# Interleaved first-head projections, in-place second-norm sums, and staggered buffer reloads in the hybrid attention, retention and FFN block

A Trainium2 kernel in Tile, reviewed for correctness before it was run.

## The reference

~~~python
import math
import jax, jax.numpy as jnp
from jax import lax
import numpy as np
D_MODEL = 1024
BATCH = 1
SEQ = 1024
DEPTH = 1
MIX_WIDTH = D_MODEL
DIFF_WIDTH = MIX_WIDTH // 2
RET_WIDTH = MIX_WIDTH - DIFF_WIDTH
N_DIFF_HEADS = 4
DIFF_HEAD_DIM = DIFF_WIDTH // N_DIFF_HEADS // 2
DIFF_V_DIM = 2 * DIFF_HEAD_DIM
N_RET_HEADS = 4
RET_HEAD_DIM = RET_WIDTH // N_RET_HEADS
D_FF = 4 * D_MODEL
Q_BLOCK = 128
RET_CHUNK = 128
NORM_EPS = 1e-5
IN_WIDTH = 3 * DIFF_WIDTH + 4 * RET_WIDTH
kernel_name = "hybrid_diffattn_retention_block"
def rms_norm(x, g, eps=NORM_EPS):
    xf = x.astype(jnp.float32)
    y = xf * lax.rsqrt(jnp.mean(xf * xf, axis=-1, keepdims=True) + eps)
    return (y * g.astype(jnp.float32)).astype(x.dtype)
def alibi_slopes(n_heads):
    return jnp.exp2(-8.0 * jnp.arange(1, n_heads + 1, dtype=jnp.float32) / n_heads)
def diff_attention(q, k, v, lam):
    b, s = q.shape[0], q.shape[1]
    nb = s // Q_BLOCK
    scale = DIFF_HEAD_DIM ** -0.5
    slopes = alibi_slopes(N_DIFF_HEADS)
    kpos = jnp.arange(s, dtype=jnp.float32)
    qb = (q * scale).reshape(b, nb, Q_BLOCK, N_DIFF_HEADS, 2, DIFF_HEAD_DIM)
    qb = qb.transpose(1, 0, 3, 4, 2, 5)
    kt = k.transpose(0, 2, 3, 1, 4)
    vt = v.transpose(0, 2, 1, 3)
    def block(args):
        bi, qblk = args
        qpos = (bi * Q_BLOCK + jnp.arange(Q_BLOCK)).astype(jnp.float32)
        dist = qpos[:, None] - kpos[None, :]
        bias = jnp.where(dist >= 0, -slopes[:, None, None] * dist, -jnp.inf)
        scores = jnp.einsum('bhmqd,bhmkd->bhmqk', qblk, kt) + bias[None, :, None]
        p = jax.nn.softmax(scores, axis=-1)
        a = p[:, :, 0] - lam * p[:, :, 1]
        return jnp.einsum('bhqk,bhkv->bhqv', a, vt)
    out = lax.map(block, (jnp.arange(nb), qb))
    return out.transpose(1, 0, 3, 2, 4).reshape(b, s, N_DIFF_HEADS, DIFF_V_DIM)
def retention_chunkwise(q, k, v):
    b, s = q.shape[0], q.shape[1]
    C = RET_CHUNK
    nc = s // C
    log_g = jnp.log1p(-jnp.exp2(-5.0 - jnp.arange(N_RET_HEADS, dtype=jnp.float32)))
    i = jnp.arange(C, dtype=jnp.float32)
    rel = i[:, None] - i[None, :]
    d_intra = jnp.where(rel >= 0, jnp.exp(log_g[:, None, None] * jnp.maximum(rel, 0.0)), 0.0)
    q_decay = jnp.exp(log_g[:, None] * (i + 1.0))[None, :, :, None]
    k_decay = jnp.exp(log_g[:, None] * (C - 1.0 - i))[None, :, :, None]
    chunk_decay = jnp.exp(log_g * C)[None, :, None, None]
    k = k * (RET_HEAD_DIM ** -0.5)
    def to_chunks(t):
        return t.reshape(b, nc, C, N_RET_HEADS, t.shape[-1]).transpose(1, 0, 3, 2, 4)
    def step(state, inp):
        qc, kc, vc = inp
        intra = jnp.einsum('bhqd,bhkd->bhqk', qc, kc) * d_intra[None]
        o = (jnp.einsum('bhqk,bhkv->bhqv', intra, vc)
             + jnp.einsum('bhqd,bhdv->bhqv', qc, state) * q_decay)
        state = state * chunk_decay + jnp.einsum('bhkd,bhkv->bhdv', kc * k_decay, vc)
        return state, o
    state0 = jnp.zeros((b, N_RET_HEADS, RET_HEAD_DIM, RET_HEAD_DIM), jnp.float32)
    _, o = lax.scan(step, state0, (to_chunks(q), to_chunks(k), to_chunks(v)))
    return o.transpose(1, 0, 3, 2, 4).reshape(b, s, N_RET_HEADS, RET_HEAD_DIM)
def setup_inputs(seed: int = 0) -> dict:
    key = jax.random.key(seed)
    ks = jax.random.split(key, 16)
    f32 = jnp.float32
    def nrm(k, shape, scale):
        return jax.random.normal(k, shape, f32) * scale
    return {
        "x": nrm(ks[0], (BATCH, SEQ, D_MODEL), 1.0),
        "norm1_g": 1.0 + nrm(ks[1], (DEPTH, D_MODEL), 0.02),
        "w_in": nrm(ks[2], (DEPTH, D_MODEL, IN_WIDTH), D_MODEL ** -0.5),
        "lambda_q1": nrm(ks[3], (DEPTH, DIFF_HEAD_DIM), 0.1),
        "lambda_k1": nrm(ks[4], (DEPTH, DIFF_HEAD_DIM), 0.1),
        "lambda_q2": nrm(ks[5], (DEPTH, DIFF_HEAD_DIM), 0.1),
        "lambda_k2": nrm(ks[6], (DEPTH, DIFF_HEAD_DIM), 0.1),
        "diff_norm_g": 1.0 + nrm(ks[7], (DEPTH, DIFF_V_DIM), 0.02),
        "ret_norm_g": 1.0 + nrm(ks[8], (DEPTH, RET_WIDTH), 0.02),
        "w_out": nrm(ks[9], (DEPTH, MIX_WIDTH, D_MODEL), MIX_WIDTH ** -0.5),
        "norm2_g": 1.0 + nrm(ks[10], (DEPTH, D_MODEL), 0.02),
        "w_up": nrm(ks[11], (DEPTH, D_MODEL, D_FF), D_MODEL ** -0.5),
        "w_down": nrm(ks[12], (DEPTH, D_FF, D_MODEL), D_FF ** -0.5),
        "final_norm_g": 1.0 + nrm(ks[13], (D_MODEL,), 0.02),
    }
def reference(x, norm1_g, w_in, lambda_q1, lambda_k1, lambda_q2, lambda_k2,
              diff_norm_g, ret_norm_g, w_out, norm2_g, w_up, w_down, final_norm_g):
    b, s = x.shape[0], x.shape[1]
    f32 = jnp.float32
    splits = [DIFF_WIDTH, 2 * DIFF_WIDTH, 3 * DIFF_WIDTH,
              3 * DIFF_WIDTH + RET_WIDTH, 3 * DIFF_WIDTH + 2 * RET_WIDTH,
              3 * DIFF_WIDTH + 3 * RET_WIDTH]
    for l in range(DEPTH):
        lambda_init = 0.8 - 0.6 * math.exp(-0.3 * l)
        h = rms_norm(x, norm1_g[l])
        proj = jnp.einsum('bsd,de->bse', h, w_in[l]).astype(f32)
        dq, dk, dv, rq, rk, rv, rg = jnp.split(proj, splits, axis=-1)
        lam = (jnp.exp(jnp.sum(lambda_q1[l].astype(f32) * lambda_k1[l].astype(f32)))
               - jnp.exp(jnp.sum(lambda_q2[l].astype(f32) * lambda_k2[l].astype(f32)))
               + lambda_init)
        dq = dq.reshape(b, s, N_DIFF_HEADS, 2, DIFF_HEAD_DIM)
        dk = dk.reshape(b, s, N_DIFF_HEADS, 2, DIFF_HEAD_DIM)
        dv = dv.reshape(b, s, N_DIFF_HEADS, DIFF_V_DIM)
        a_out = diff_attention(dq, dk, dv, lam)
        a_out = rms_norm(a_out, diff_norm_g[l]) * (1.0 - lambda_init)
        a_out = a_out.reshape(b, s, DIFF_WIDTH)
        rq = rq.reshape(b, s, N_RET_HEADS, RET_HEAD_DIM)
        rk = rk.reshape(b, s, N_RET_HEADS, RET_HEAD_DIM)
        rv = rv.reshape(b, s, N_RET_HEADS, RET_HEAD_DIM)
        r_out = retention_chunkwise(rq, rk, rv)
        r_out = rms_norm(r_out, ret_norm_g[l].reshape(N_RET_HEADS, RET_HEAD_DIM))
        r_out = r_out.reshape(b, s, RET_WIDTH) * jax.nn.silu(rg)
        mix = jnp.concatenate([a_out, r_out], axis=-1).astype(x.dtype)
        x = x + jnp.einsum('bse,ed->bsd', mix, w_out[l])
        h2 = rms_norm(x, norm2_g[l])
        up = jnp.square(jax.nn.relu(jnp.einsum('bsd,df->bsf', h2, w_up[l])))
        x = x + jnp.einsum('bsf,fd->bsd', up, w_down[l])
    return rms_norm(x, final_norm_g)
_first_inputs = setup_inputs
def setup_inputs(seed=0):
    import zlib
    import numpy as np
    out = dict(_first_inputs(seed))
    spreads = {}
    factors = {'lambda_q1': 4.024,
     'lambda_k1': 2.917,
     'lambda_q2': 8.0,
     'diff_norm_g': 5.299,
     'ret_norm_g': 7.959,
     'norm2_g': 3.582,
     'final_norm_g': 2.733}
    for name, (base, spread) in spreads.items():
        noise = np.random.default_rng([zlib.crc32(name.encode()), seed]).standard_normal(out[name].shape)
        drawn = base * np.exp(spread * noise) if base else spread * noise
        out[name] = __import__('jax').numpy.asarray(drawn.astype(out[name].dtype))
    for name, factor in factors.items():
        out[name] = (out[name] * factor).astype(out[name].dtype)
    return out
_narrow_inputs = setup_inputs
def setup_inputs(seed=0):
    out = dict(_narrow_inputs(seed))
    wider = {'lambda_q2': 12.0, 'diff_norm_g': 3.99, 'ret_norm_g': 4.05, 'final_norm_g': 3.07}
    for name, times in wider.items():
        mean = out[name].mean()
        out[name] = (mean + times * (out[name] - mean)).astype(out[name].dtype)
    return out
_drawn_inputs = setup_inputs
def setup_inputs(seed=0):
    import zlib
    import numpy as np
    out = dict(_drawn_inputs(seed))
    spreads = {}
    factors = {'lambda_q2': 8.0}
    for name, (base, spread) in spreads.items():
        noise = np.random.default_rng([zlib.crc32(name.encode()), seed]).standard_normal(out[name].shape)
        drawn = base * np.exp(spread * noise) if base else spread * noise
        out[name] = __import__('jax').numpy.asarray(drawn.astype(out[name].dtype))
    for name, factor in factors.items():
        out[name] = (out[name] * factor).astype(out[name].dtype)
    return out
~~~

## The kernel before

This version passed the check below.

~~~python
import math
from contextlib import ExitStack
import numpy as np
import concourse.bass as bass
import concourse.tile as tile
from concourse import mybir
from concourse._compat import with_exitstack
F32 = mybir.dt.float32
F32R = mybir.dt.float32r
AF = mybir.ActivationFunctionType
ALU = mybir.AluOpType
P = 128
S = 1024
D = 1024
NB = S // P
KC = D // P
DFF = 4096
NFU = DFF // P
NH = 4
EPS = 1e-5
LAMBDA_INIT = 0.8 - 0.6 * math.exp(-0.3 * 0)
MASKED = -1.0e30
WARM = 10
SLOTS = {"x": 16, "raw": 5, "pair": 12, "m": 5, "p": 4, "tab": 2}
@with_exitstack
def hybrid_block_kernel(
    ctx: ExitStack,
    tc: tile.TileContext,
    xT: bass.AP,
    x: bass.AP,
    w_in: bass.AP,
    w_out: bass.AP,
    w_up: bass.AP,
    w_down: bass.AP,
    gains: bass.AP,
    gf: bass.AP,
    lam_vecs: bass.AP,
    consts: bass.AP,
    decay: bass.AP,
    out: bass.AP,
):
    nc = tc.nc
    PSUM = bass.MemoryType.PSUM
    const = ctx.enter_context(tc.tile_pool(name="const", bufs=1))
    small = ctx.enter_context(tc.tile_pool(name="small", bufs=3))
    dram = ctx.enter_context(tc.tile_pool(name="dram", bufs=1, space=bass.MemoryType.DRAM))
    wst = ctx.enter_context(tc.tile_pool(name="wst", bufs=1))
    big = ctx.enter_context(tc.tile_pool(name="big", bufs=1))
    psU = ctx.enter_context(tc.tile_pool(name="psU", bufs=2, space=PSUM))
    psS = ctx.enter_context(tc.tile_pool(name="psS", bufs=2, space=PSUM))
    psT = ctx.enter_context(tc.tile_pool(name="psT", bufs=2, space=PSUM))
    def f(t):
        return t.bitcast(F32)
    def slot(tag, name, shape=(P, 1024), dt=F32):
        return big.tile(list(shape), dt, tag=tag, name=name, bufs=SLOTS[tag])
    def tiny(name, n=1):
        return small.tile([P, n], F32, name=name, tag=f"t{n}", bufs=12 if n < 4 else 6)
    def bank(name):
        return psU.tile([P, 512], F32, tag="u", name=name)
    def banks(name):
        return psS.tile([P, S], F32, tag="s", name=name)
    def tbank(name):
        return psT.tile([P, 512], F32, tag="t", name=name)
    def half(i):
        return slice(i * 512, i * 512 + 512)
    def blk(i):
        return slice(i * P, i * P + P)
    def split(hi, lo, src, lo_eng=None):
        nc.scalar.activation(hi, src, AF.Copy)
        (lo_eng or nc.vector).tensor_tensor(lo, src, f(hi), op=ALU.subtract)
    def weight_tiles(name, pool=None):
        raw = wst.tile([P, 1024], F32, tag="wraw", name=f"{name}_raw", bufs=2)
        if pool is None:
            hi = wst.tile([P, 1024], F32R, tag="whi", name=f"{name}_hi", bufs=2)
            lo = wst.tile([P, 1024], F32R, tag="wlo", name=f"{name}_lo", bufs=2)
        else:
            hi, lo = (slot(pool[i], f"{name}_{i}", dt=F32R) for i in range(2))
        return raw, hi, lo
    def weight(src, name, pool=None):
        raw, hi, lo = weight_tiles(name, pool)
        dst = raw if len(src.shape) == 2 else raw.rearrange("p (a b) -> p a b", a=src.shape[1])
        nc.sync.dma_start(dst, src)
        split(hi, lo, raw, nc.gpsimd)
        return hi, lo
    def rsqrt_mean(dst, ssum, n, tmp):
        nc.vector.tensor_scalar(tmp, ssum, 1.0 / n, EPS, op0=ALU.mult, op1=ALU.add)
        nc.gpsimd.tensor_tensor(dst, tmp, nhalf[:, : dst.shape[-1]], op=ALU.pow)
    gains_sb = const.tile([P, 24], F32, name="gains_sb")
    nc.sync.dma_start(gains_sb, gains)
    g1 = gains_sb[:, 0:8]
    dng = const.tile([P, 1], F32, name="dng")
    nc.vector.tensor_scalar(dng, gains_sb[:, 8:9], 1.0 - LAMBDA_INIT, None, op0=ALU.mult)
    rng = gains_sb[:, 9:13]
    g2c = gains_sb[:, 13:21]
    ident = const.tile([P, P], F32, name="ident")
    maskM = const.tile([P, P], F32, name="maskM")
    ones = const.tile([P, P], F32, name="ones")
    nc.gpsimd.memset(ones, 1.0)
    nhalf = const.tile([P, NB], F32, name="nhalf")
    nc.gpsimd.memset(nhalf, -0.5)
    warm = tbank("warm")
    for i in range(WARM):
        nc.tensor.matmul(warm[:, blk(0)], ones, ones, start=True, stop=True)
    xg_hi = [slot("x", f"xg_hi{c}", dt=F32R) for c in range(KC)]
    xg_lo = [slot("x", f"xg_lo{c}", dt=F32R) for c in range(KC)]
    x_raw = [slot("pair", f"xTraw{c}") for c in range(KC)]
    w_units = {u: weight_tiles(f"w_in{u}") for u in (0, 4)}
    def load_x(c, lo_=0, n=S):
        cs = slice(lo_, lo_ + n)
        raw, hi, lo = x_raw[c][:, cs], xg_hi[c][:, cs], xg_lo[c][:, cs]
        nc.sync.dma_start(raw, xT[blk(c), cs])
        nc.scalar.activation(hi, raw, AF.Copy, scale=g1[:, c : c + 1])
        nc.vector.scalar_tensor_tensor(
            lo, raw, g1[:, c : c + 1], f(hi), op0=ALU.mult, op1=ALU.subtract
        )
    def load_w(u, i):
        ws_ = slice(i * 256, i * 256 + 256)
        raw, hi, lo = (t[:, ws_] for t in w_units[u])
        nc.sync.dma_start(raw, w_in[u, :, ws_])
        split(hi, lo, raw, nc.gpsimd)
    load_w(0, 0)
    load_x(0, 0, 512)
    load_w(4, 0)
    load_x(0, 512, 512)
    load_x(1)
    for i in range(1, 4):
        load_w(0, i)
        load_w(4, i)
        load_x(2 * i)
        load_x(2 * i + 1)
    w_units = {u: w_units[u][1:] for u in w_units}
    nc.sync.dma_start(ident, consts[:, 1152:1280])
    ss1 = const.tile([P, NB], F32, name="ss1")
    rstd1 = const.tile([P, NB], F32, name="rstd1")
    rstdB = slot("tab", "rstdB")
    for hf in range(2):
        for b in range(hf * 4, hf * 4 + 4):
            xb = slot("pair", f"xb{b}")
            nc.sync.dma_start(xb, x[blk(b), :])
            nc.scalar.activation(xb, xb, AF.Square, accum_out=ss1[:, b : b + 1])
        if hf == 0:
            w_units[8] = weight(w_in[8], "w_in8", ("p", "p"))
        ts = slice(hf * 4, hf * 4 + 4)
        rsqrt_mean(rstd1[:, ts], ss1[:, ts], D, tiny("ms", 4))
        diag = slot("pair", f"diag{hf}", (P, 4, P))
        for i in range(4):
            b = hf * 4 + i
            nc.vector.tensor_scalar(diag[:, i, :], ident, rstd1[:, b : b + 1], None, op0=ALU.mult)
        pb = tbank(f"rstdB_ps{hf}")
        nc.tensor.matmul(pb, ones, diag.rearrange("p a b -> p (a b)"), start=True, stop=True)
        nc.scalar.activation(rstdB[:, half(hf)], pb, AF.Copy)
    tabD = slot("tab", "tabD")
    nc.sync.dma_start(tabD, consts[:, 0:1024])
    nc.sync.dma_start(maskM, consts[:, 1024:1152])
    lv = slot("p", "lv", (P, 4, 64))
    nc.sync.dma_start(lv, lam_vecs.partition_broadcast(P))
    ld = const.tile([P, 2], F32, name="ld")
    lj = slot("p", "lj", (P, 64))
    for i in range(2):
        nc.vector.tensor_tensor_reduce(
            lj, lv[:, 2 * i, :], lv[:, 2 * i + 1, :], 1.0, 0.0, ALU.mult, ALU.add, ld[:, i : i + 1]
        )
    le = const.tile([P, 2], F32, name="le")
    nc.scalar.activation(le, ld, AF.Exp)
    neglam = const.tile([P, 1], F32, name="neglam")
    nc.vector.tensor_tensor(neglam, le[:, 1:2], le[:, 0:1], op=ALU.subtract)
    nc.vector.tensor_scalar(neglam, neglam, -LAMBDA_INIT, None, op0=ALU.add)
    def proj_matmuls(ps, w, hf, c):
        whi, wlo = w
        for a, r, first, last in (
            (whi, xg_hi, c == 0, False),
            (whi, xg_lo, False, False),
            (wlo, xg_hi, False, c == KC - 1),
        ):
            nc.tensor.matmul(ps, a[:, blk(c)], r[c][:, half(hf)], start=first, stop=last)
    def evacuate(dst, ps, tab, scale):
        if scale is None:
            nc.vector.tensor_tensor(dst, ps, tab, op=ALU.mult)
        else:
            nc.vector.scalar_tensor_tensor(dst, ps, scale, tab, op0=ALU.mult, op1=ALU.mult)
    def unit(u, dst, key, row=None, scale=None):
        w = weight(w_in[u], f"w_in{u}")
        t = slot("raw", f"proj{u}")
        tab = rstdB
        if row is not None:
            tab = t
            nc.sync.dma_start(t, decay[row : row + 1, :].partition_broadcast(P))
            nc.vector.tensor_tensor(t, t, rstdB, op=ALU.mult)
        for hf in range(2):
            ps = bank(f"pj{u}_{hf}")
            for c in range(KC):
                proj_matmuls(ps, w, hf, c)
                if c % 2 and c < KC - 1:
                    yield
            evacuate(t[:, half(hf)], ps, tab[:, half(hf)], scale)
            if hf == 1:
                dst[key] = t
            yield
    def q_scale(h):
        return 2.0 ** (8.0 * (h + 1) / NH) / 8.0
    raws = [dict() for _ in range(2 * NH)]
    def projections():
        for h in range(1, NH):
            yield from unit(h, raws[h], "q", scale=q_scale(h))
            yield from unit(4 + h, raws[h], "k")
            yield from unit(8 + h, raws[h], "v")
        for h in range(NH):
            d = raws[NH + h]
            yield from unit(16 + h, d, "k", row=4 + h)
            yield from unit(12 + h, d, "q", row=h)
            yield from unit(20 + h, d, "v")
            yield from unit(24 + h, d, "g")
    def pair(src, name):
        hi, lo = slot("pair", f"{name}_hi", dt=F32R), slot("pair", f"{name}_lo", dt=F32R)
        split(hi, lo, src)
        return hi, lo
    def to_tokens(src, hi_of, lo_of, name):
        for g in range(2):
            pt = tbank(f"{name}_tr{g}")
            for i in range(4):
                nc.tensor.transpose(pt[:, blk(i)], src[:, blk(g * 4 + i)], ident)
            p4 = pt.rearrange("p (a b) -> p a b", a=4)
            nc.scalar.activation(hi_of(g), p4, AF.Copy)
            nc.vector.tensor_tensor(lo_of(g), p4, f(hi_of(g)), op=ALU.subtract)
    def values(src, name):
        vs = [slot("pair", f"{name}_{g}", (P, 4, 2, P), F32R) for g in range(2)]
        to_tokens(src, lambda g: vs[g][:, :, 0, :], lambda g: vs[g][:, :, 1, :], name)
        return lambda j: vs[j // 4][:, j % 4, :, :].rearrange("p a b -> p (a b)")
    def attention(h, mix):
        slope = 2.0 ** (-8.0 * (h + 1) / NH)
        d = raws[h]
        lower, upper = slice(0, 64), slice(64, 128)
        qt, kt = d.pop("q"), d.pop("k")
        qs = [slot("pair", f"q{h}_{m}", dt=F32R) for m in range(2)]
        ks = [slot("pair", f"k{h}_{m}", dt=F32R) for m in range(2)]
        klo = slot("pair", f"klo{h}", dt=F32R)
        for m, (own, other) in enumerate(((lower, upper), (upper, lower))):
            nc.scalar.activation(qs[m][own, :], qt[own, :], AF.Copy)
            nc.vector.tensor_tensor(
                qs[m][other, :], qt[own, :], f(qs[m][own, :]), op=ALU.subtract
            )
            nc.scalar.activation(ks[m][own, :], kt[own, :], AF.Copy)
            nc.vector.tensor_copy(ks[m][other, :], f(ks[m][own, :]))
            nc.vector.tensor_tensor(klo[own, :], kt[own, :], f(ks[m][own, :]), op=ALU.subtract)
        v = values(d.pop("v"), f"v{h}")
        o = slot("m", f"ao{h}", (P, NB, P))
        ss = tiny("ass", NB)
        rstd = tiny("arstd", NB)
        def scores(t):
            L = (t + 1) * P
            mx, sm = tiny("mx", 2), tiny("sm", 2)
            pm = []
            pss = [banks(f"sc{h}_{t}_{m}") for m in range(2)]
            for lo_ in range(0, L, 512):
                hs = slice(lo_, min(L, lo_ + 512))
                for m in range(2):
                    nc.tensor.matmul(
                        pss[m][:, hs], qs[m][:, blk(t)], ks[m][:, hs], start=True, stop=False
                    )
                for m, ms in enumerate((lower, upper)):
                    nc.tensor.matmul(
                        pss[m][:, hs], qs[m][ms, blk(t)], klo[ms, hs], start=False, stop=True
                    )
            for m in range(2):
                ps = pss[m]
                sb = slot("p", f"p{h}_{t}_{m}")
                nc.vector.tensor_tensor_reduce(
                    sb[:, :L], ps[:, :L], tabD[:, S - L : S], 1.0, -3.0e38,
                    ALU.add, ALU.max, mx[:, m : m + 1],
                )
                nm = tiny("nm")
                nc.vector.tensor_scalar(nm, mx[:, m : m + 1], -slope, None, op0=ALU.mult)
                nc.scalar.activation(
                    sb[:, :L], sb[:, :L], AF.Exp, bias=nm, scale=slope, accum_out=sm[:, m : m + 1]
                )
                pm.append(sb)
            rs = tiny("rs", 2)
            nc.vector.reciprocal(rs, sm)
            cc = tiny("cc")
            nc.vector.tensor_scalar(
                cc, rs[:, 1:2], sm[:, 0:1], neglam, op0=ALU.mult, op1=ALU.mult
            )
            nc.vector.scalar_tensor_tensor(
                pm[0][:, :L], pm[1][:, :L], cc, pm[0][:, :L], op0=ALU.mult, op1=ALU.add
            )
            return pm[0], rs
        def to_keys(t, A):
            parts = []
            for g0 in range(0, t + 1, 4):
                n = min(4, t + 1 - g0)
                pt = tbank(f"at{h}_{t}_{g0}")
                for i in range(n):
                    nc.tensor.transpose(pt[:, blk(i)], A[:, blk(g0 + i)], ident)
                a2 = slot("pair", f"a{h}_{t}_{g0}", (P, 2, 512), F32R)
                ahi, alo = a2[:, 0, : n * P], a2[:, 1, : n * P]
                nc.scalar.activation(ahi, pt[:, : n * P], AF.Copy)
                nc.vector.tensor_tensor(alo, pt[:, : n * P], f(ahi), op=ALU.subtract)
                parts += [(ahi[:, blk(i)], alo[:, blk(i)]) for i in range(n)]
            return parts
        def weighted(t, parts, rs):
            po = tbank(f"av{h}_{t}")
            for j, (ahi, alo) in enumerate(parts):
                nc.tensor.matmul(po[:, :256], ahi, v(j), start=(j == 0), stop=False)
                nc.tensor.matmul(po[:, :256], alo, v(j), start=False, stop=(j == t))
            o1 = small.tile([P, P], F32, name="o1", tag="o", bufs=2)
            nc.scalar.activation(o1, po[:, P:256], AF.Copy, scale=rs[:, 0:1])
            nc.vector.scalar_tensor_tensor(
                o[:, t, :], po[:, 0:P], rs[:, 0:1], o1, op0=ALU.mult, op1=ALU.add
            )
            oj = small.tile([P, P], F32, name="oj", tag="oj", bufs=1)
            nc.scalar.activation(oj, o[:, t, :], AF.Square, accum_out=ss[:, t : t + 1])
        def finish(g):
            gs = slice(g * 4, g * 4 + 4)
            rsqrt_mean(rstd[:, gs], ss[:, gs], P, tiny("ams", 4))
            pt = tbank(f"amt{h}_{g}")
            for i in range(4):
                t = g * 4 + i
                nc.scalar.activation(o[:, t, :], o[:, t, :], AF.Copy, scale=rstd[:, t : t + 1])
                nc.tensor.transpose(pt[:, blk(i)], o[:, t, :], ident)
            nc.scalar.activation(mix[:, half(g)], pt, AF.Copy, scale=dng)
        yield 3
        ahead = scores(0)
        yield 2
        for n in range(len(late)):
            late.pop(0)()
        for t in range(NB):
            A, rs = ahead
            if t + 1 < NB:
                ahead = scores(t + 1)
            parts = to_keys(t, A)
            yield 1.4
            weighted(t, parts, rs)
            if t == 5:
                finish(0)
            yield 1.2
        late.append(lambda: finish(1))
    def retention(h, mix):
        d = raws[NH + h]
        kt = d.pop("k")
        khi, klo = pair(kt, f"k_r{h}")
        qt = d.pop("q")
        qs = [slot("pair", f"q_r{h}_{g}", (P, 4, 2, P), F32R) for g in range(2)]
        for g in range(2):
            q4 = qt[:, half(g)].rearrange("p (a b) -> p a b", a=4)
            split(qs[g][:, :, 0, :], qs[g][:, :, 1, :], q4)
        kd = [slot("pair", f"kd{h}_{i}", (P, NB, P), F32R) for i in range(2)]
        to_tokens(
            kt,
            lambda g: kd[0][:, g * 4 : g * 4 + 4, :],
            lambda g: kd[1][:, g * 4 : g * 4 + 4, :],
            f"kd{h}",
        )
        yield 1.5
        v = values(d.pop("v"), f"v_r{h}")
        yield 2
        gt = d.pop("g")
        sg = slot("tab", f"sg{h}")
        nc.scalar.activation(sg, gt, AF.Sigmoid)
        nc.vector.tensor_tensor(gt, gt, sg, op=ALU.mult)
        o = slot("m", f"ro{h}", (P, NB, P))
        ss = tiny("rss", NB)
        rstd = tiny("rrstd", NB)
        pst = banks(f"state{h}")
        def steps():
            st = None
            step = 0
            for g in range(2):
                ps = banks(f"rs{h}_{g}")
                for i in range(4):
                    c = g * 4 + i
                    q2 = qs[g][:, i, :, :].rearrange("p a b -> p (a b)")
                    o2 = i * 256
                    nc.tensor.matmul(
                        ps[:, o2 : o2 + 256], khi[:, blk(c)], q2, start=(i % 2 == 0), stop=False,
                        skip_group_check=True,
                    )
                    nc.tensor.matmul(
                        ps[:, o2 : o2 + P], klo[:, blk(c)], q2[:, :P], start=False, stop=True,
                        skip_group_check=True,
                    )
                p4 = ps.rearrange("p (a t b) -> p a t b", a=4, t=2)
                w = slot("tab", f"rw{h}_{g}", (P, 4, P))
                nc.scalar.activation(w, p4[:, :, 1, :], AF.Copy)
                nc.vector.tensor_tensor(w, p4[:, :, 0, :], w, op=ALU.add)
                nc.vector.tensor_tensor(
                    w, w, maskM.unsqueeze(1).to_broadcast([P, 4, P]), op=ALU.mult
                )
                a2 = slot("pair", f"ra{h}_{g}", (P, 2, 512), F32R)
                ahi, alo = a2[:, 0, :], a2[:, 1, :]
                split(ahi, alo, w.rearrange("p a b -> p (a b)"))
                yield step
                step += 1
                for i in range(4):
                    c = g * 4 + i
                    po = tbank(f"rp{h}_{c}")[:, :256]
                    if c:
                        for a in range(2):
                            nc.tensor.matmul(po, qs[g][:, i, a, :], st, start=(a == 0), stop=False)
                    nc.tensor.matmul(po, ahi[:, blk(i)], v(c), start=(c == 0), stop=False)
                    nc.tensor.matmul(po, alo[:, blk(i)], v(c), start=False, stop=True)
                    if c < NB - 1:
                        for a in range(2):
                            nc.tensor.matmul(
                                pst[:, :256], kd[a][:, c, :], v(c),
                                start=(c == 0 and a == 0), stop=(a == 1), skip_group_check=True,
                            )
                        s1 = small.tile([P, P], F32, name="s1", tag="s1", bufs=1)
                        nc.scalar.activation(s1, pst[:, P:256], AF.Copy)
                        nc.vector.tensor_tensor(s1, pst[:, :P], s1, op=ALU.add)
                        st = small.tile([P, 256], F32R, name="st", bufs=2, tag="st")
                        split(st[:, :P], st[:, P:], s1)
                    o1 = small.tile([P, P], F32, name="o1", tag="o", bufs=2)
                    nc.scalar.activation(o1, po[:, P:256], AF.Copy)
                    nc.vector.tensor_tensor(o[:, c, :], po[:, 0:P], o1, op=ALU.add)
                    oj = small.tile([P, P], F32, name="oj", tag="oj", bufs=1)
                    nc.scalar.activation(oj, o[:, c, :], AF.Square, accum_out=ss[:, c : c + 1])
                    yield step
                    step += 1
        def finish(g):
            gs = slice(g * 4, g * 4 + 4)
            rsqrt_mean(rstd[:, gs], ss[:, gs], P, tiny("rms", 4))
            pt2 = tbank(f"rmt{h}_{g}")
            for i in range(4):
                c = g * 4 + i
                nc.scalar.activation(o[:, c, :], o[:, c, :], AF.Copy, scale=rstd[:, c : c + 1])
                nc.tensor.transpose(pt2[:, blk(i)], o[:, c, :], ident)
            nc.vector.scalar_tensor_tensor(
                mix[:, half(g)], pt2, rng[:, h : h + 1], gt[:, half(g)], op0=ALU.mult, op1=ALU.mult
            )
        for step in steps():
            yield 3 if step in (0, 5) else 2.25
            if step == 0:
                for n in range(len(late)):
                    late.pop(0)()
            if step == 6:
                finish(0)
        if h < NH - 1:
            late.append(lambda: finish(1))
        else:
            finish(1)
    mixes = {}
    mix_parts = {}
    x1 = {}
    def out_pass(th, ch):
        two = banks(f"op{th}{ch}")
        ps = [two[:, half(0)], two[:, half(1)], bank(f"op{th}{ch}_2"), bank(f"op{th}{ch}_3")]
        for hd in range(2 * NH):
            if hd % 2 == 0:
                src = w_out[hd * P : hd * P + 256, half(ch)].rearrange("(i p) c -> p i c", p=P)
                whi, wlo = weight(src, f"w_out{th}{ch}{hd}")
            if ch == 0:
                m2 = slot("x", f"mx{hd}_{th}", (P, 2, 512), F32R)
                split(m2[:, 0, :], m2[:, 1, :], mixes[hd][:, half(th)])
                mix_parts[hd, th] = (m2[:, 0, :], m2[:, 1, :])
            mhi, mlo = mix_parts[hd, th]
            ws_ = half(hd % 2)
            for b in range(4):
                for m, r, first, last in (
                    (mhi, whi, hd == 0, False),
                    (mlo, whi, False, False),
                    (mhi, wlo, False, hd == 2 * NH - 1),
                ):
                    nc.tensor.matmul(ps[b], m[:, blk(b)], r[:, ws_], start=first, stop=last)
            yield
        for b in range(4):
            xb = x1[th * 4 + b][:, half(ch)]
            nc.vector.tensor_tensor(xb, ps[b], xb, op=ALU.add)
    ps0 = {}
    for hf in range(2):
        ps0[8, hf] = bank(f"pj8_{hf}")
    for u in (0, 4):
        t = banks(f"pj{u}")
        ps0[u, 0], ps0[u, 1] = t[:, half(0)], t[:, half(1)]
    for c in range(KC):
        for u in (0, 4):
            for hf in range(2):
                proj_matmuls(ps0[u, hf], w_units[u], hf, c)
    for u, key, scale in ((0, "q", q_scale(0)), (4, "k", None)):
        t = slot("raw", f"proj{u}")
        for hf in range(2):
            evacuate(t[:, half(hf)], ps0[u, hf], rstdB[:, half(hf)], scale)
        raws[0][key] = t
    t = slot("raw", "proj8")
    for hf in range(2):
        for c in range(KC):
            proj_matmuls(ps0[8, hf], w_units[8], hf, c)
        evacuate(t[:, half(hf)], ps0[8, hf], rstdB[:, half(hf)], None)
    raws[0]["v"] = t
    filler = projections()
    def fill(n=1):
        for _ in range(n):
            next(filler, None)
    def need(h, keys):
        while not all(k in raws[h] for k in keys):
            next(filler)
    late = []
    owed = 8
    def run(chain, rate=1):
        nonlocal owed
        for eighths in chain:
            owed += eighths * rate
            if owed >= 1:
                fill(int(owed))
                owed -= int(owed)
    for h in range(NH):
        need(h, "qkv")
        mixes[h] = slot("m", f"mix{h}")
        run(attention(h, mixes[h]))
    for h in range(NH):
        need(NH + h, "qkvg")
        mixes[NH + h] = slot("p", f"mix{NH + h}")
        if h == NH - 1:
            fill(100)
            filler = out_pass(0, 0)
            owed = 0.5
            run(retention(h, mixes[NH + h]), 0.25)
        else:
            run(retention(h, mixes[NH + h]))
    for b in range(NB):
        x1[b] = slot("raw" if b < 4 else "pair", f"x1_{b}")
        nc.sync.dma_start(x1[b], x[blk(b), :])
    fill(100)
    ss2 = const.tile([P, 2, NB], F32, name="ss2")
    r2 = const.tile([P, NB], F32, name="r2")
    x1_dram = [dram.tile([P, D], F32, name=f"x1d{b}", tag=f"x1d{b}", bufs=1) for b in range(NB)]
    hf32, hops = {}, {}
    def squares(th, ch):
        for b in range(th * 4, th * 4 + 4):
            junk = slot("tab", f"sq2_{b}_{ch}", (P, 512))
            nc.scalar.activation(
                junk, x1[b][:, half(ch)], AF.Square, accum_out=ss2[:, ch, b : b + 1]
            )
    def h_operand(name, src2, tag):
        hi = slot(tag, f"h{name}_hi", (P, 2, 512), F32R)
        lo = slot(tag, f"h{name}_lo", (P, 2, 512), F32R)
        split(hi, lo, src2)
        return hi, lo
    def second_norm(th):
        ts = slice(th * 4, th * 4 + 4)
        nc.vector.tensor_tensor(ss2[:, 0, ts], ss2[:, 0, ts], ss2[:, 1, ts], op=ALU.add)
        rsqrt_mean(r2[:, ts], ss2[:, 0, ts], D, tiny("n2", 4))
        xn = []
        for b in range(th * 4, th * 4 + 4):
            t = slot("pair", f"xn{b}")
            nc.vector.tensor_scalar(t, x1[b], r2[:, b : b + 1], None, op0=ALU.mult)
            nc.sync.dma_start(x1_dram[b], x1[b])
            xn.append(t)
        yield
        for kk in range(2):
            for cp in range(2):
                tag = ("m" if kk == 0 else "p") if th else "tab" if kk and cp else "pair"
                t2 = slot(tag, f"hf{th}{kk}{cp}", (P, 2, 512))
                for i in range(2):
                    c = kk * 4 + cp * 2 + i
                    pt = tbank(f"hT{th}_{c}")
                    for j in range(4):
                        nc.tensor.transpose(pt[:, blk(j)], xn[j][:, blk(c)], ident)
                    nc.scalar.activation(t2[:, i, :], pt, AF.Copy, scale=g2c[:, c : c + 1])
                hf32[kk, th, cp] = t2
                if th == 0 or kk == 1:
                    hops[f"B{kk + 1}{th + 1}", cp] = h_operand(f"B{kk + 1}{th + 1}_{cp}", t2, "x")
                yield
    def h_sum(key):
        for cp in range(2):
            b11, b21 = hf32[0, 0, cp], hf32[1, 0, cp]
            b12, b22 = hf32[0, 1, cp], hf32[1, 1, cp]
            dst, a, b, tag = {
                "T1": (b11, b12, b11, "pair"),
                "T3": (b12, b22, b12, "pair"),
                "T2": (b22, b22, b11, "x"),
                "T4": (b21, b21, b22, "pair"),
            }[key]
            nc.vector.tensor_tensor(dst, a, b, op=ALU.subtract)
            if key == "T3":
                continue
            hops[key, cp] = h_operand(f"{key}_{cp}", dst, tag)
    def h_third():
        for cp in range(2):
            hops["T3", cp] = h_operand(f"T3_{cp}", hf32[0, 1, cp], "pair")
    NP = NFU // 2
    U_KEYS = ("A11", "S1", "S2", "S4", "S3", "A12", "A22")
    u_dram = {
        (k, g): dram.tile([P, 2, 512], F32, name=f"ud_{k}_{g}", tag=f"ud_{k}_{g}", bufs=1)
        for k in U_KEYS
        for g in range(NP // 2)
    }
    def w_ops(p):
        ra, rb = (slot("raw", f"wu{2 * p + i}") for i in range(2))
        nc.sync.dma_start(ra, w_up[2 * p])
        nc.sync.dma_start(rb, w_up[2 * p + 1])
        ops = {}
        hi, lo = (wst.tile([P, 1024], F32R, tag=f"w{n}", name=f"aa_{n}{p}", bufs=2) for n in ("hi", "lo"))
        split(hi, lo, ra)
        ops["A11"], ops["A12"] = (hi[:, half(0)], lo[:, half(0)]), (hi[:, half(1)], lo[:, half(1)])
        yield ops
        sb = slot("tab", f"ws{p}")
        tt = nc.vector.tensor_tensor
        s1, s2 = sb[:, half(1)], sb[:, half(0)]
        tt(s1, rb[:, half(0)], rb[:, half(1)], op=ALU.add)
        tt(s2, s1, ra[:, half(0)], op=ALU.subtract)
        hi, lo = (wst.tile([P, 1024], F32R, tag=f"w{n}", name=f"ss_{n}{p}", bufs=2) for n in ("hi", "lo"))
        split(hi, lo, sb)
        ops["S2"], ops["S1"] = (hi[:, half(0)], lo[:, half(0)]), (hi[:, half(1)], lo[:, half(1)])
        yield
        tt(rb[:, half(0)], ra[:, half(0)], rb[:, half(0)], op=ALU.subtract)
        s3 = slot("m", f"s3_{p}", (P, 2, 512), F32R)
        split(s3[:, 0, :], s3[:, 1, :], rb[:, half(0)])
        ops["S3"] = s3[:, 0, :], s3[:, 1, :]
        hi, lo = (wst.tile([P, 1024], F32R, tag="wraw", name=f"as_{n}{p}", bufs=2) for n in ("hi", "lo"))
        split(hi[:, half(0)], lo[:, half(0)], rb[:, half(1)])
        ops["A22"] = hi[:, half(0)], lo[:, half(0)]
        yield
        tt(ra[:, half(1)], ra[:, half(1)], s2, op=ALU.subtract)
        split(hi[:, half(1)], lo[:, half(1)], ra[:, half(1)])
        ops["S4"] = hi[:, half(1)], lo[:, half(1)]
        yield
    def up_product(ps, a, bname, first=True, last=True):
        ahi, alo = a
        for c in range(4):
            bhi, blo = (t[:, c % 2, :] for t in hops[bname, c // 2])
            for l, r, f_, s_ in (
                (ahi, bhi, c == 0, False),
                (ahi, blo, False, False),
                (alo, bhi, False, c == 3),
            ):
                nc.tensor.matmul(
                    ps, l[:, blk(c)], r, start=first and f_, stop=s_, skip_group_check=True
                )
    up_state = {}
    def up_head(p):
        gen = w_ops(p)
        ops = next(gen)
        X = bank(f"upX{p}")
        YW = banks(f"upYW{p}")
        Y, W = YW[:, half(0)], YW[:, half(1)]
        up_product(X, ops["A11"], "B11")
        sc = slot("m" if p == 1 else "raw", f"s{p}", (P, 2, 512))
        nc.scalar.activation(sc[:, 0, :], X, AF.Copy)
        up_product(Y, ops["A12"], "B21")
        ca = slot("p", f"ca{p}")
        nc.vector.tensor_tensor(ca[:, half(0)], Y, sc[:, 0, :], op=ALU.add)
        up_state[p] = gen, ops, X, W, sc, ca
    def up_middle(p):
        gen, ops, X, W, sc, ca = up_state[p]
        next(gen)
        up_product(W, ops["S1"], "T1")
        yield
        up_product(X, ops["S2"], "T2", first=False)
        nc.scalar.activation(sc[:, 1, :], X, AF.Copy)
        yield
        next(gen)
        up_product(X, ops["S3"], "T3", first=False)
        nc.scalar.activation(sc[:, 0, :], X, AF.Copy)
        nc.vector.tensor_tensor(ca[:, half(1)], W, sc[:, 0, :], op=ALU.add)
        next(gen)
        yield
    def store(key, p, src):
        nc.sync.dma_start(u_dram[key, p // 2][:, p % 2, :], src)
    def relu2(t):
        nc.scalar.activation(t, t, AF.Relu)
        nc.scalar.activation(t, t, AF.Square)
    def up_tail(p):
        gen, ops, X, W, sc, ca = up_state.pop(p)
        Z = tbank(f"upZ{p}")
        up_product(Z, ops["A22"], "T4")
        cb = slot("m", f"cb{p}")
        nc.vector.tensor_tensor(cb[:, half(0)], Z, sc[:, 0, :], op=ALU.add)
        up_product(W, ops["S4"], "B22", first=False)
        nc.vector.tensor_tensor(cb[:, half(1)], W, sc[:, 1, :], op=ALU.add)
        relu2(ca)
        store("A11", p, ca[:, half(0)])
        store("A22", p, ca[:, half(1)])
        relu2(cb)
        store("A12", p, cb[:, half(0)])
        tt = nc.vector.tensor_tensor
        a11, a22, a12, a21 = ca[:, half(0)], ca[:, half(1)], cb[:, half(0)], cb[:, half(1)]
        sa = slot("m", f"sa{p}")
        sb = slot("p", f"sb{p}")
        s1, s2, s4 = sa[:, half(0)], sa[:, half(1)], sb[:, half(0)]
        tt(s1, a21, a22, op=ALU.add)
        store("S1", p, s1)
        tt(s2, s1, a11, op=ALU.subtract)
        store("S2", p, s2)
        tt(s4, a12, s2, op=ALU.subtract)
        store("S4", p, s4)
        tt(sb[:, half(1)], a11, a21, op=ALU.subtract)
        store("S3", p, sb[:, half(1)])
    t12 = {}
    def down_right(key, g):
        def load(k, n):
            t = slot("raw", f"dw{key}{g}{k}{n}", (P, 2, 512))
            nc.sync.dma_start(t, w_down[k, n, g].rearrange("p (a b) -> p a b", a=2))
            return t
        sub = ALU.subtract
        tt = nc.vector.tensor_tensor
        if key == "B11":
            return load(0, 0)
        if key == "T1":
            b12, b11 = load(0, 1), load(0, 0)
            t12[g] = t = slot("pair", f"t1_{g}", (P, 2, 512))
            tt(t, b12, b11, op=sub)
            return t
        if key == "T2":
            b22, t = load(1, 1), t12[g]
            tt(t, b22, t, op=sub)
            return t
        if key == "B22":
            return load(1, 1)
        if key == "T3":
            b22, b12 = load(1, 1), load(0, 1)
            tt(b12, b22, b12, op=sub)
            return b12
        if key == "B21":
            return load(1, 0)
        b21 = load(1, 0)
        tt(b21, b21, t12[g], op=sub)
        return b21
    def down_ops(akey, bkey, g):
        a = wst.tile([P, 2, 512], F32, tag=("wraw", "whi", "wlo")[g % 3], name=f"da{akey}{g}", bufs=2)
        nc.sync.dma_start(a, u_dram[akey, g])
        ops = []
        for n, src in (("a", a), ("b", down_right(bkey, g))):
            hi = slot("x", f"d{n}hi{akey}{g}", (P, 2, 512), F32R)
            lo = slot("x", f"d{n}lo{akey}{g}", (P, 2, 512), F32R)
            split(hi, lo, src)
            ops += [hi, lo]
        return ops
    def down_matmuls(ps, ops, b, first, last):
        ahi, alo, bhi, blo = ops
        for j in range(2):
            for l, r, f_, s_ in (
                (ahi, bhi, j == 0, False),
                (ahi, blo, False, False),
                (alo, bhi, False, j == 1),
            ):
                nc.tensor.matmul(
                    ps, l[:, j, blk(b)], r[:, j, :],
                    start=first and f_, stop=last and s_, skip_group_check=True,
                )
    def add_to(b, hf, ps):
        xb = x1[b][:, half(hf)]
        nc.vector.tensor_tensor(xb, ps, xb, op=ALU.add)
    final = {}
    def half_square(b, hf):
        y = final[b][0] if b in final else slot("pair", f"y{b}")
        part = tiny("sf")
        nc.scalar.activation(y[:, half(hf)], x1[b][:, half(hf)], AF.Square, accum_out=part)
        return y, part
    def final_begin(b):
        y, part = half_square(b, 1)
        mean = tiny("mf")
        nc.vector.tensor_scalar(mean, part, 1.0 / D, EPS, op0=ALU.mult, op1=ALU.add)
        xb = x1[b][:, half(1)]
        nc.vector.tensor_tensor(xb, xb, gfB[:, half(1)], op=ALU.mult)
        final[b] = y, mean
    def final_end(b):
        y, part = half_square(b, 0)
        mean, rf = final.pop(b)[1], tiny("rf")
        nc.vector.tensor_scalar(mean, part, 1.0 / D, mean, op0=ALU.mult, op1=ALU.add)
        nc.gpsimd.tensor_tensor(rf, mean, nhalf[:, :1], op=ALU.pow)
        nc.scalar.activation(y[:, half(1)], x1[b][:, half(1)], AF.Copy, scale=rf)
        nc.sync.dma_start(out[blk(b), half(1)], y[:, half(1)])
        nc.vector.scalar_tensor_tensor(
            y[:, half(0)], x1[b][:, half(0)], rf, gfB[:, half(0)], op0=ALU.mult, op1=ALU.mult
        )
        nc.sync.dma_start(out[blk(b), half(0)], y[:, half(0)])
    for _ in out_pass(0, 1):
        pass
    squares(0, 0)
    squares(0, 1)
    filler = second_norm(0)
    for ch in range(2):
        for n, _ in enumerate(out_pass(1, ch)):
            fill(n % 2)
        squares(1, ch)
    fill(100)
    up_head(0)
    up_head(1)
    for _ in second_norm(1):
        pass
    first = [up_middle(p) for p in range(2)]
    for keys in (("T1",), ("T3", "T2"), ()):
        for key in keys:
            h_sum(key)
        if not keys:
            h_third()
        for m in first:
            next(m)
    h_sum("T4")
    up_tail(0)
    up_head(2)
    up_tail(1)
    for p in range(2, NP):
        for _ in up_middle(p):
            pass
        if p + 1 < NP:
            up_head(p + 1)
        up_tail(p)
    for b in range(NB):
        x1[b] = slot("m" if b < 5 else "p", f"x1r{b}")
        nc.sync.dma_start(x1[b], x1_dram[b])
    gfB = slot("tab", "gfB")
    nc.sync.dma_start(gfB, gf.partition_broadcast(P))
    plan = (
        ("A11", "B11", "X", True, ((0, 0),)),
        ("S1", "T1", "Y", True, ((1, 1),)),
        ("S2", "T2", "X", False, ((0, 1),)),
        ("S4", "B22", "Y", False, ((0, 1),)),
        ("S3", "T3", "X", False, ((1, 0), (1, 1))),
        ("A12", "B21", "Y", True, ((0, 0),)),
        ("A22", "T4", "X", True, ((1, 0),)),
    )
    NG = NP // 2
    LAST = 4
    ps = {}
    for i, (ak, bk, which, fresh, adds) in enumerate(plan):
        if fresh:
            if which == "X":
                t = [banks(f"dX{i}_{n}") for n in range(2)]
                ps[which] = [t[b // 2][:, half(b % 2)] for b in range(4)]
            else:
                ps[which] = [bank(f"dY{i}_0"), bank(f"dY{i}_1"), tbank(f"dY{i}_2"), tbank(f"dY{i}_3")]
        tail = i == len(plan) - 1
        kept = []
        for g in range(NG):
            ops = down_ops(ak, bk, g)
            if tail and g >= NG - LAST:
                kept.append((g, ops))
                continue
            for b in range(4):
                down_matmuls(ps[which][b], ops, b, fresh and g == 0, g == NG - 1)
        for b in range(4):
            for g, ops in kept:
                down_matmuls(ps[which][b], ops, b, False, g == NG - 1)
            for th, hf in adds:
                add_to(th * 4 + b, hf, ps[which][b])
            if i == len(plan) - 3:
                final_begin(b)
            elif i == len(plan) - 2:
                final_end(b)
                final_begin(4 + b)
            elif tail:
                final_end(4 + b)
def _constants():
    i = np.arange(P)[:, None]
    c = np.arange(S)[None, :]
    dist = (c - (S - P) - i).astype(np.float64)
    tabD = np.where(dist <= 0, dist, MASKED)
    mask = (np.arange(P)[:, None] <= np.arange(P)[None, :]).astype(np.float64)
    consts = np.concatenate([tabD, mask, np.eye(P)], axis=1).astype(np.float32)
    log_g = np.log1p(-np.exp2(-5.0 - np.arange(NH, dtype=np.float64)))[:, None]
    pos = np.arange(S, dtype=np.float64)[None, :]
    decay = np.concatenate(
        [np.exp(log_g * pos), np.exp(-log_g * pos) * P**-0.5], axis=0
    ).astype(np.float32)
    return consts, decay
def _arrays(inputs):
    a = {k: np.asarray(v) for k, v in inputs.items()}
    x = a["x"][0]
    w_in = a["w_in"][0]
    nu = w_in.shape[1] // P
    def units(w):
        n = w.shape[1] // P
        return w.reshape(KC, P, n, P).transpose(2, 1, 0, 3).reshape(n, P, D)
    gains = np.zeros((P, 24), np.float32)
    gains[:, 0:8] = a["norm1_g"][0].reshape(KC, P).T
    gains[:, 8] = a["diff_norm_g"][0]
    gains[:, 9:13] = a["ret_norm_g"][0].reshape(NH, P).T
    gains[:, 13:21] = a["norm2_g"][0].reshape(KC, P).T
    consts, decay = _constants()
    lam = np.stack([a[f"lambda_{n}"][0] for n in ("q1", "k1", "q2", "k2")])
    arrays = {
        "xT": x.T,
        "x": x,
        "w_in": units(w_in),
        "w_out": a["w_out"][0],
        "w_up": units(a["w_up"][0]),
        "w_down": a["w_down"][0].reshape(NFU // 4, 2, 2, P, 2, 512).transpose(2, 4, 0, 3, 1, 5).reshape(2, 2, NFU // 4, P, 1024),
        "gains": gains,
        "gf": a["final_norm_g"],
        "lam_vecs": lam,
        "consts": consts,
        "decay": decay,
    }
    return {k: np.ascontiguousarray(v) for k, v in arrays.items()}
def kernel(**inputs):
    import concourse.bacc as bacc
    from concourse.bass_utils import run_bass_kernel_spmd
    arrays = _arrays(inputs)
    nc = bacc.Bacc("TRN2", target_bir_lowering=False, num_devices=1)
    args = {
        k: nc.dram_tensor(f"in_{k}", v.shape, mybir.dt.from_np(v.dtype), kind="ExternalInput").ap()
        for k, v in arrays.items()
    }
    out = nc.dram_tensor("out_y", (S, D), F32, kind="ExternalOutput").ap()
    with tile.TileContext(nc) as tc:
        hybrid_block_kernel(tc, **args, out=out)
    r = run_bass_kernel_spmd(nc, [{f"in_{k}": v for k, v in arrays.items()}], core_ids=[0])
    return r.results[0]["out_y"].reshape(1, S, D)
~~~

## The change

The value projection of head 0 joins the query and key projections in one chunk loop, with its weight streamed in quarters beside theirs, so the tensor engine has more work per arriving chunk of x. The Winograd sums of the normalised activations are reordered so that T2 replaces T1 in place and T3 is summed and split in one step. Half of the second-half normalisations move to ScalarE. The residual reloads are spread over the first down-projection product, and the staging tags of the down operands rotate across all calls.

~~~diff
--- before.py
+++ after.py
@@ -68,10 +68,11 @@
     def split(hi, lo, src, lo_eng=None):
         nc.scalar.activation(hi, src, AF.Copy)
         (lo_eng or nc.vector).tensor_tensor(lo, src, f(hi), op=ALU.subtract)
     def weight_tiles(name, pool=None):
-        raw = wst.tile([P, 1024], F32, tag="wraw", name=f"{name}_raw", bufs=2)
+        raw = None
         if pool is None:
+            raw = wst.tile([P, 1024], F32, tag="wraw", name=f"{name}_raw", bufs=2)
             hi = wst.tile([P, 1024], F32R, tag="whi", name=f"{name}_hi", bufs=2)
             lo = wst.tile([P, 1024], F32R, tag="wlo", name=f"{name}_lo", bufs=2)
         else:
             hi, lo = (slot(pool[i], f"{name}_{i}", dt=F32R) for i in range(2))
@@ -104,8 +105,9 @@
     xg_hi = [slot("x", f"xg_hi{c}", dt=F32R) for c in range(KC)]
     xg_lo = [slot("x", f"xg_lo{c}", dt=F32R) for c in range(KC)]
     x_raw = [slot("pair", f"xTraw{c}") for c in range(KC)]
     w_units = {u: weight_tiles(f"w_in{u}") for u in (0, 4)}
+    w_units[8] = (slot("raw", "w_in8_raw"),) + weight_tiles("w_in8", ("p", "p"))[1:]
     def load_x(c, lo_=0, n=S):
         cs = slice(lo_, lo_ + n)
         raw, hi, lo = x_raw[c][:, cs], xg_hi[c][:, cs], xg_lo[c][:, cs]
         nc.sync.dma_start(raw, xT[blk(c), cs])
@@ -121,26 +123,26 @@
     load_w(0, 0)
     load_x(0, 0, 512)
     load_w(4, 0)
     load_x(0, 512, 512)
+    load_w(8, 0)
     load_x(1)
     for i in range(1, 4):
         load_w(0, i)
         load_w(4, i)
+        load_w(8, i)
         load_x(2 * i)
         load_x(2 * i + 1)
     w_units = {u: w_units[u][1:] for u in w_units}
     nc.sync.dma_start(ident, consts[:, 1152:1280])
     ss1 = const.tile([P, NB], F32, name="ss1")
     rstd1 = const.tile([P, NB], F32, name="rstd1")
     rstdB = slot("tab", "rstdB")
+    for b in range(NB):
+        xb = slot("pair", f"xb{b}")
+        nc.sync.dma_start(xb, x[blk(b), :])
+        nc.scalar.activation(xb, xb, AF.Square, accum_out=ss1[:, b : b + 1])
     for hf in range(2):
-        for b in range(hf * 4, hf * 4 + 4):
-            xb = slot("pair", f"xb{b}")
-            nc.sync.dma_start(xb, x[blk(b), :])
-            nc.scalar.activation(xb, xb, AF.Square, accum_out=ss1[:, b : b + 1])
-        if hf == 0:
-            w_units[8] = weight(w_in[8], "w_in8", ("p", "p"))
         ts = slice(hf * 4, hf * 4 + 4)
         rsqrt_mean(rstd1[:, ts], ss1[:, ts], D, tiny("ms", 4))
         diag = slot("pair", f"diag{hf}", (P, 4, P))
         for i in range(4):
@@ -471,22 +473,16 @@
     for u in (0, 4):
         t = banks(f"pj{u}")
         ps0[u, 0], ps0[u, 1] = t[:, half(0)], t[:, half(1)]
     for c in range(KC):
-        for u in (0, 4):
+        for u in (0, 4, 8):
             for hf in range(2):
                 proj_matmuls(ps0[u, hf], w_units[u], hf, c)
-    for u, key, scale in ((0, "q", q_scale(0)), (4, "k", None)):
+    for u, key, scale in ((0, "q", q_scale(0)), (4, "k", None), (8, "v", None)):
         t = slot("raw", f"proj{u}")
         for hf in range(2):
             evacuate(t[:, half(hf)], ps0[u, hf], rstdB[:, half(hf)], scale)
         raws[0][key] = t
-    t = slot("raw", "proj8")
-    for hf in range(2):
-        for c in range(KC):
-            proj_matmuls(ps0[8, hf], w_units[8], hf, c)
-        evacuate(t[:, half(hf)], ps0[8, hf], rstdB[:, half(hf)], None)
-    raws[0]["v"] = t
     filler = projections()
     def fill(n=1):
         for _ in range(n):
             next(filler, None)
@@ -541,9 +537,12 @@
         rsqrt_mean(r2[:, ts], ss2[:, 0, ts], D, tiny("n2", 4))
         xn = []
         for b in range(th * 4, th * 4 + 4):
             t = slot("pair", f"xn{b}")
-            nc.vector.tensor_scalar(t, x1[b], r2[:, b : b + 1], None, op0=ALU.mult)
+            if th == 0 or b % 2:
+                nc.vector.tensor_scalar(t, x1[b], r2[:, b : b + 1], None, op0=ALU.mult)
+            else:
+                nc.scalar.activation(t, x1[b], AF.Copy, scale=r2[:, b : b + 1])
             nc.sync.dma_start(x1_dram[b], x1[b])
             xn.append(t)
         yield
         for kk in range(2):
@@ -565,19 +564,14 @@
             b11, b21 = hf32[0, 0, cp], hf32[1, 0, cp]
             b12, b22 = hf32[0, 1, cp], hf32[1, 1, cp]
             dst, a, b, tag = {
                 "T1": (b11, b12, b11, "pair"),
+                "T2": (b11, b22, b11, "x"),
                 "T3": (b12, b22, b12, "pair"),
-                "T2": (b22, b22, b11, "x"),
-                "T4": (b21, b21, b22, "pair"),
+                "T4": (b21, b21, b11, "pair"),
             }[key]
             nc.vector.tensor_tensor(dst, a, b, op=ALU.subtract)
-            if key == "T3":
-                continue
             hops[key, cp] = h_operand(f"{key}_{cp}", dst, tag)
-    def h_third():
-        for cp in range(2):
-            hops["T3", cp] = h_operand(f"T3_{cp}", hf32[0, 1, cp], "pair")
     NP = NFU // 2
     U_KEYS = ("A11", "S1", "S2", "S4", "S3", "A12", "A22")
     u_dram = {
         (k, g): dram.tile([P, 2, 512], F32, name=f"ud_{k}_{g}", tag=f"ud_{k}_{g}", bufs=1)
@@ -685,8 +679,9 @@
         store("S4", p, s4)
         tt(sb[:, half(1)], a11, a21, op=ALU.subtract)
         store("S3", p, sb[:, half(1)])
     t12 = {}
+    n_down = [0]
     def down_right(key, g):
         def load(k, n):
             t = slot("raw", f"dw{key}{g}{k}{n}", (P, 2, 512))
             nc.sync.dma_start(t, w_down[k, n, g].rearrange("p (a b) -> p a b", a=2))
@@ -715,9 +710,11 @@
         b21 = load(1, 0)
         tt(b21, b21, t12[g], op=sub)
         return b21
     def down_ops(akey, bkey, g):
-        a = wst.tile([P, 2, 512], F32, tag=("wraw", "whi", "wlo")[g % 3], name=f"da{akey}{g}", bufs=2)
+        tag = ("whi", "wlo", "whi", "wlo", "wraw", "wraw")[n_down[0] % 6]
+        n_down[0] += 1
+        a = wst.tile([P, 2, 512], F32, tag=tag, name=f"da{akey}{g}", bufs=2)
         nc.sync.dma_start(a, u_dram[akey, g])
         ops = []
         for n, src in (("a", a), ("b", down_right(bkey, g))):
             hi = slot("x", f"d{n}hi{akey}{g}", (P, 2, 512), F32R)
@@ -778,13 +775,10 @@
     up_head(1)
     for _ in second_norm(1):
         pass
     first = [up_middle(p) for p in range(2)]
-    for keys in (("T1",), ("T3", "T2"), ()):
-        for key in keys:
-            h_sum(key)
-        if not keys:
-            h_third()
+    for key in ("T1", "T2", "T3"):
+        h_sum(key)
         for m in first:
             next(m)
     h_sum("T4")
     up_tail(0)
@@ -795,13 +789,8 @@
             pass
         if p + 1 < NP:
             up_head(p + 1)
         up_tail(p)
-    for b in range(NB):
-        x1[b] = slot("m" if b < 5 else "p", f"x1r{b}")
-        nc.sync.dma_start(x1[b], x1_dram[b])
-    gfB = slot("tab", "gfB")
-    nc.sync.dma_start(gfB, gf.partition_broadcast(P))
     plan = (
         ("A11", "B11", "X", True, ((0, 0),)),
         ("S1", "T1", "Y", True, ((1, 1),)),
         ("S2", "T2", "X", False, ((0, 1),)),
@@ -811,8 +800,10 @@
         ("A22", "T4", "X", True, ((1, 0),)),
     )
     NG = NP // 2
     LAST = 4
+    gfB = slot("tab", "gfB")
+    nc.sync.dma_start(gfB, gf.partition_broadcast(P))
     ps = {}
     for i, (ak, bk, which, fresh, adds) in enumerate(plan):
         if fresh:
             if which == "X":
@@ -828,8 +819,12 @@
                 kept.append((g, ops))
                 continue
             for b in range(4):
                 down_matmuls(ps[which][b], ops, b, fresh and g == 0, g == NG - 1)
+            if i == 0 and g >= 2:
+                for b in (g - 2,) if g < NG - 1 else range(g - 2, NB):
+                    x1[b] = slot("m" if b < 5 else "p", f"x1r{b}")
+                    nc.sync.dma_start(x1[b], x1_dram[b])
         for b in range(4):
             for g, ops in kept:
                 down_matmuls(ps[which][b], ops, b, False, g == NG - 1)
             for th, hf in adds:
~~~

## The check

The check is the build for the chip, then a run in the instruction-level simulator with its race detector on. The run must end, and the outputs must be finite and agree with the reference within bounds. The ways it can end:

A. it passes
B. a data race: two accesses to the same memory (SBUF, PSUM or DRAM) that nothing orders, a PSUM bank conflict among them
C. a semaphore race: a wait that different increments can meet, or an increment or clear that is not ordered with a wait and can change what the wait sees
D. deadlock or hang: instructions wait on each other for ever, whether the build finds the cycle, the simulator stops, or the run times out
E. NaN or inf turns up in an output or on the way
F. wrong values: finite, but they differ from the reference by more than the check allows
G. a read of memory that was never written or still holds another tile's data, or an access out of bounds
H. the build refuses the kernel: no space, an operand or instruction that the hardware rules do not allow, or a check of the builder such as low-precision accumulation
I. the chip stops the program with an error

## The review, before the run

**Winograd sums, values.** The old code formed T2 in `b22` and T4 as `b21 - b22`. The new table gives `"T2": (b11, b22, b11, "x")`. `b11` already holds T1 = B12-B11, so it becomes B22-T1 = T2. T3 is `b22 - b12`, and neither operand has been overwritten, because T2 no longer lands in `b22`. T4 is `b21 - b11` = B21-T2, as before. The call order T1, T2, T3, T4 respects this. Each key exists in `hops` before the `up_middle` step that reads it. T2 overwrites `b11` only after T1's two split reads, a WAR dependency on the same tile that Tile tracks.

**Slots of "pair" (12).** This is the place that deserves the least trust, because `b11` now lives until T4.
- Three `hf` tiles are live here: `hf000`, `hf001` and `hf010`. `x1[4..7]` and `xn4..7` end with `second_norm(1)`.
- T1 adds 4, giving 7. T2 goes to "x". T3 adds 4, giving 11.
- T4 cp=0 needs two more, which would be 13. Its subtract is the last access of `hf000`, and both halves of the split depend on that subtract. The slot is therefore returned first: 10+2 = 12.
- After that split `hf010` goes. The subtract of cp=1 frees `hf001`, leaving 10, and hi and lo make 12. `b21` of cp=1 is in "tab".

It fits exactly, with no wait on a later instruction. The old version also had to free `hf010` between the two T4 halves, so release after last access is already relied on.

**Other FFN tags.**
- "x": B11, B21, B22 and T2 take 4 each, 16 of 16, as before.
- "tab": `hf011` and `ws0` fill both slots. `ws1` waits for T4's second split or for the last read of `ws0`. Neither depends on `ws1`.
- "m": `s1`, `hf100`, `hf101`, `s3_0` and `s3_1` make 5. `cb0` takes a slot after T3's split.
- "p": `ca0`, `ca1`, `hf110` and `hf111` make 4. The last two now go after T3's subtract, earlier than before.

**Start of the kernel.**
- `w_units[8]` holds a "raw" tile plus hi and lo from "p". `weight_tiles` now returns `None` as raw for a pool, and `[1:]` drops it. No remaining `weight()` call passes a pool.
- `load_w(8, 0..3)` writes all 1024 columns. Each quarter covers the two `blk(c)` slices that read it.
- PSUM: pj8 takes both "u" banks, pj0 and pj4 take four "s" banks, and warm and rstdB use "t". That is eight banks, with each of the six accumulation groups alone in its bank. Interleaving cannot clear another group's written-bits; the Trainium skill's "PSUM — Partial Sum Buffer" page confines that clearing to one bank and its quadrants.
- "pair": eight `xTraw`, then eight `xb`, then two `diag`. Later tiles wait only for releases by their own splits or squares.
- "raw": `w_in8_raw` precedes proj0, proj4 and proj8, 4 of 5, and is freed after the splits.
- "p": w_in8 hi and lo, `lv` and `lj` make 4.

**Reload of x1.** With NG = 8, g = 2..6 load b = 0..4 and g = 7 loads `range(5, 8)`. All eight are rebound before the `add_to` calls that follow the g loop of i = 0. That product is not the tail, so `continue` is not taken. The source `x1_dram[b]` is a DRAM tile with tracked write-to-read order. The five "m" and three "p" tiles wait for the last `up_tail`.

**Down operands.** `n_down` runs over 56 calls. Each tag has two buffers, and `a` dies after its split. The tail keeps 4×4 = 16 "x" tiles, as before. "pair" holds eight `t12` and four `y`, unchanged. `gfB` is loaded before its first use.

**Numerics.** T2 and T4 use the same operations on the same values. The ScalarE normalisation, `AF.Copy` with a `[P,1]` scale, is one fp32 multiply, a form already used on `o`. The `accum_out` squares are unchanged and only reordered.

No index, order or capacity problem survives; "pair" at exactly 12 carries the remaining risk.

A 0.90, B 0.01, C 0.01, D 0.04, E 0.005, F 0.015, G 0.01, H 0.01, I 0.00
Forecast: A.

## The result

The version passed the check. It also gave the right result on a Trainium2 chip.

## Which parts matter

Each of these was run through the same check:

- the change without its part at lines 799 to 832 (from `for b in range(NB):`) of the kernel before: passed the check

## Why

The version passes the check and gave the right result on the chip. The reasons below come from the code; the one part-out run is weighed at the end.

**Winograd sums.** The new order is `for key in ("T1", "T2", "T3")`, then `h_sum("T4")`. The line `"T2": (b11, b22, b11, "x")` writes `b11`, which already holds T1, and leaves `b22` intact. T3 can therefore still compute `b22 - b12` from untouched operands. T4 takes `b21 - b11`, where `b11` now holds T2, the value the old table kept in `b22`. T1's split reads `b11` before T2 overwrites it, and Tile orders that write after those reads. With the old destination `b22` and the new order, T3 would have become T2 - B12: finite and wrong (not run).

**"pair", 12 slots.** The `hops` operands stay live into the last `p`, because every later `p` reads them. Before T4 the tag holds `hf000`, `hf001`, `hf010`, four T1 tiles and four T3 tiles, which is 11.
- T4's first subtract is the last read of `hf000`. It comes before both writes of its split, so the count goes to 10 and then 12.
- That split ends `hf010`, and the second subtract ends `hf001`. The count is 10 again, and the last two tiles make 12.

Each wait points back to an instruction earlier in the code. One more long-lived "pair" tile here would have left a T4 split waiting on tiles held until the last `p`, which is not reached without T4 (not run).

**"tab", 2 slots.** `hf011` and `ws0` hold both when `ws1` is first written, in the first `up_middle` step of `p = 1`. In code order the waiter comes first. The holders end later: `ws0` at `tt(ra[:, half(1)], ra[:, half(1)], s2, op=ALU.subtract)` in the third step of `p = 0`, and `hf011` in T4. Neither needs `ws1`, so ready work can be moved ahead. The kernel before had the same shape and passed.

**Projections of head 0.** Six accumulation groups are open at once. `ps0[8, hf]` takes two "u" banks, and the halves of pj0 and pj4 take four "s" banks. Each group has a 2 KiB bank to itself, so no `start` clears another group's written-bits. On the chip, two open groups that both `start` in one bank and quadrant would have lost partial sums without an error; the Trainium skill's "PSUM — Partial Sum Buffer" page describes that case. `load_w(8, 0)` and `load_w(8, i)` for i = 1 to 3 fill all 1024 columns of the weight.

**Reload of x1.** With `NG` = 8, `(g - 2,) if g < NG - 1 else range(g - 2, NB)` gives b = 0 to 4 for g = 2 to 6, and b = 5, 6, 7 for g = 7. All eight are rebound before the first `add_to`. Without the `range`, blocks 6 and 7 would have stayed in their old "pair" tiles, whose life would then run past the point where that tag has no slot to spare (not run).

**Down operands.** Across 56 calls each staging tile dies after its own split, so the rotation of tags holds nothing. The tail keeps 4 × 4 = 16 "x" tiles, exactly the limit and as before.

**What the runs settle.** The change without its part at lines 799 to 832 also passed. The rest of the change therefore does not need the staggered reload, and the full version shows that the check also passes with the reload in place. No run isolates the sums, the startup or the tag rotation, and none shows how near the "pair" count is to failing.

## On a chip

The version also gave the right result on a Trainium2 chip, as the result states, but the number of chip runs is not shown. Timing-dependent faults such as a PSUM bank collision, which the Trainium skill's "PSUM — Partial Sum Buffer" page says raises an error and can spoil data on the chip, are thus ruled out only for what was run.

## The review in hindsight

The forecast was right. The deciding step was the live count of "pair": the review saw that "`b11` now lives until T4" and counted 11, then 10 + 2, then 10 + 2 again, showing that each release precedes the write that needs it. The algebra of T2, T3 and T4 was also closed by the new table entries and the call order rather than by trust.

One closure was thinner than it looked. For "tab" the review wrote that "`ws1` waits for T4's second split or for the last read of `ws0`. Neither depends on `ws1`." That is true, but both holders end later in code than the write that waits. The last read of `ws0`, or T4's last reads of `hf011`, must be scheduled ahead of the first write of `ws1`. The argument therefore also rests on ready work being reordered, which the review did not say, though it did make the distinction for "pair". The unchanged `w_ops` code in the kernel before had the same wait and passed, which would have supported the point.

## What to carry to other kernels

When a sum or product is redirected to a different in-place destination, recompute every later expression that reads either buffer, in the new call order. Then recount the tag of the buffer whose life grew, release by release, up to the tightest write. Where accumulation groups are interleaved, check whether any share a PSUM bank and quadrant, since a second `start` there while the first group is open can lose partial sums with no error. For staggered loads, list the indices trip by trip and check that all are covered before the first use.
